# A change to a kernel

A Trainium2 kernel in raw Bass for eight cores. Each change is traced through the code before it is run; then its result is given, and at the end why.

## The inputs

From the reference program:

~~~python
D_MODEL = 1024
BATCH = 8
SEQ = 2048
DEPTH = 1
EPS = 1e-6
MLA_HEADS = 8
MLA_NOPE = 64
MLA_ROPE = 32
MLA_VDIM = 64
MLA_Q_RANK = 384
MLA_KV_RANK = 256
MLA_QK = MLA_NOPE + MLA_ROPE
MLA_WIDTH = MLA_HEADS * MLA_VDIM
ROPE_THETA = 10000.0
Q_BLOCK = 128
GLA_HEADS = 4
GLA_DK = D_MODEL // 2
GLA_DV = D_MODEL
GLA_HK = GLA_DK // GLA_HEADS
GLA_HV = GLA_DV // GLA_HEADS
GLA_GATE_RANK = 16
GLA_GATE_NORM = 16.0
GLA_CHUNK = 64
SPLITS = (MLA_Q_RANK, MLA_KV_RANK, MLA_ROPE, MLA_WIDTH,
          GLA_DK, GLA_DK, GLA_DV, GLA_GATE_RANK, GLA_DV,
          D_MODEL, D_MODEL)
D_IN = sum(SPLITS)
def setup_inputs(seed: int = 0) -> dict:
    key = jax.random.key(seed)
    ks = jax.random.split(key, 20)
    def w(k, shape, fan_in):
        return jax.random.normal(k, shape, jnp.float32) * fan_in ** -0.5
    def gain(k, shape):
        return 1.0 + 0.02 * jax.random.normal(k, shape, jnp.float32)
    x = jax.random.normal(ks[0], (BATCH, SEQ, D_MODEL), jnp.float32)
    positions = (jnp.arange(SEQ, dtype=jnp.int32)[None, :]
                 + jax.random.randint(ks[1], (BATCH, 1), 0, 64, dtype=jnp.int32))
    return {
        'x': x,
        'positions': positions,
        'g_in': gain(ks[2], (DEPTH, D_MODEL)),
        'w_in': w(ks[3], (DEPTH, D_MODEL, D_IN), D_MODEL),
        'g_q': gain(ks[4], (DEPTH, MLA_Q_RANK)),
        'w_uq': w(ks[5], (DEPTH, MLA_Q_RANK, MLA_HEADS * MLA_QK), MLA_Q_RANK),
        'g_kv': gain(ks[6], (DEPTH, MLA_KV_RANK)),
        'w_ukv': w(ks[7], (DEPTH, MLA_KV_RANK, MLA_HEADS * (MLA_NOPE + MLA_VDIM)), MLA_KV_RANK),
        'w_gla_gate': w(ks[8], (DEPTH, GLA_GATE_RANK, GLA_DK), GLA_GATE_RANK),
        'b_gla_gate': 0.01 * jax.random.normal(ks[9], (DEPTH, GLA_DK), jnp.float32),
        'g_gla': gain(ks[10], (DEPTH, GLA_HV)),
        'w_proj_mla': w(ks[11], (DEPTH, MLA_WIDTH, D_MODEL), MLA_WIDTH),
        'w_proj_gla': w(ks[12], (DEPTH, GLA_DV, D_MODEL), GLA_DV),
        'w_out': w(ks[13], (DEPTH, D_MODEL, D_MODEL), D_MODEL),
        'g_final': gain(ks[14], (D_MODEL,)),
    }
~~~

## The kernel

This version passes the check below. Parts that the changes do not touch are left out, as marked.

~~~python
import math
import numpy as np
import concourse.bass as bass
import concourse.mybir as mybir
from concourse.bass_utils import run_bass_kernel_spmd
F32 = mybir.dt.float32
BF16 = mybir.dt.bfloat16
I32 = mybir.dt.int32
AF = mybir.ActivationFunctionType
ALU = mybir.AluOpType
DSZ = {F32: 4, BF16: 2, I32: 4}
S = 2048
D = 1024
NT = 16
NC4 = 4
EPS = 1e-6
DIN = 6320
C_CQ, C_CKV, C_KR, C_ZM, C_QG, C_KG, C_VG, C_ALR, C_ZG, C_GM, C_GG = (
    0, 384, 640, 672, 1184, 1696, 2208, 3232, 3248, 4272, 5296)
NXB = 4
NPT = 3
UNITS = 40
SCALE = 96.0 ** -0.5
TWO_PI = 2 * math.pi
C1 = 6.28125
C2 = TWO_PI - C1
class Arena:
    def __init__(self, nc, nbytes):
        self.t = nc.alloc_sbuf_tensor("arena", [128, nbytes // 4], F32)
        self.nbytes = nbytes
        self.top = 0
        self.views = {F32: self.t}
    def at(self, off, dtype, n):
        sz = DSZ[dtype]
        assert off % 4 == 0 and off + n * sz <= self.nbytes, ("SBUF arena overflow", off, n * sz, self.nbytes)
        if dtype not in self.views:
            self.views[dtype] = self.t.bitcast(dtype)
        return self.views[dtype][:, off // sz: off // sz + n]
    def tile(self, dtype, n, align=64):
        off = (self.top + align - 1) // align * align
        self.top = off + n * DSZ[dtype]
        return self.at(off, dtype, n)
class Banks:
    def __init__(self, nc):
        self.full = [nc.alloc_semaphore(f"bank{b}_full") for b in range(8)]
        self.drained = [nc.alloc_semaphore(f"bank{b}_drained") for b in range(8)]
        self.n_full = [0] * 8
        self.n_drained = [0] * 8
        self.of = {}
    def take(self, key, b, drains=1, fills=1):
        before = self.n_drained[b]
        self.n_full[b] += fills
        self.n_drained[b] += drains
        self.of[key] = (b, self.n_full[b], before, self.n_drained[b])
class Engine:
    def __init__(self, e):
        self.e = e
        self.seen = {}
    def wait_ge(self, sem, value):
        if value > self.seen.get(sem.name, 0):
            self.seen[sem.name] = value
            self.e.wait_ge(sem, value)
def r3(ap, a):
    return ap.rearrange("p (a b) -> p a b", a=a)
def k3(dram2d):
    return dram2d.rearrange("(kc p) n -> p kc n", p=128)
PIECES = {"lat": 8, "sm": 8, "X1": 3, "X2": 3, "q": 3, "k": 2, "v": 4, "qg": 8, "kg": 8}
def group(key):
    n = PIECES[key[0]]
    return [("F", key, k) for k in range(n)]
def order_front():
    def quarters(c):
        q0 = group(("lat", c, 0)) + group(("lat", c, 1)) + [("ones", c, 0)]
        if c > 0:
            q0 += group(("k", 0, c - 1)) + group(("v", 0, c - 1))
        q0 += group(("lat", c, 2))
        q1 = [("ones", c, 1)] + group(("sm", c)) + [("ones", c, 2)] + group(("lat", c, 3))
        q2 = group(("lat", c, 4)) + [("ones", c, 3)]
        q3 = [("ones", c, 4)]
        if c < 3:
            q2 += group(("X1", c)) + group(("X2", c))
            q3 += group(("q", 0, c))
        return [q0, q1, q2, q3]
    out = [("rtr", 0, 0), ("rtr", 0, 1), ("xs", 0), ("xs", 1)]
    for t in range(NT):
# ... lines 86 to 93 left out
    for part in quarters(3):
        out += part
    return out
def attention_units():
    return [(p, c, hh, k) for p in range(4) for c in range(NC4) for hh in range(2) for k in range(2 * c + 2)]
N_QKG = (6, 7, 7, 12)
def order_attention():
    units = attention_units()
    qkg = [(w, l, c) for c in range(NC4) for l in range(4) for w in ("qg", "kg")]
    out = []
    fill, done, cost, total = [], 0, 0.0, 1.0
    def weight(u):
        p, c, hh, k = units[u]
        return 0.6 + 0.6 if k == 2 * c + 1 else 1.0
    for u in range(len(units) + 2):
        if u < len(units):
            if u % UNITS == 0:
# ... lines 111 to 119 left out
                groups += mine
                out += fill[done:]
                fill, done, cost = [f for g in groups for f in group(g)], 0, 0.0
                total = sum(weight(v) for v in range(u, u + UNITS))
            out.append(("S", u))
        if u >= 2:
            out.append(("PV", u - 2))
        if u < len(units):
            cost += weight(u)
            until = min(len(fill), int(math.ceil(len(fill) * cost / total)))
            out += fill[done:until]
            done = until
    return out
def order_gates():
    chains = [(c, l) for c in range(NC4) for l in range(4)]
    out = []
    for i in range(2 * NT):
        out.append(("vg", i // 2, i % 2))
        if i % 2 == 0:
            j = i // 2
            out += [("gate",) + chains[j], ("gexp",) + chains[j], ("gln",) + chains[j], ("scan",) + chains[j]]
            if j > 0:
                out += [("gexps",) + chains[j - 1], ("gmul",) + chains[j - 1]]
    out += [("gexps",) + chains[-1], ("gmul",) + chains[-1]]
    return out
def order_gla():
    zg = [("zg", m, c) for c in range(NC4) for m in range(8)]
# ... lines 147 to 150 left out
    for i in range(2 * NT + 3):
# ... lines 152 to 160 left out
        if 0 <= i - 3 < 2 * NT:
            out.append(("st2b", i - 3))
    return out + groups[done:]
def order_merge():
    return [(which, m, c) for which in ("ym", "yg") for m in range(8) for c in range(NC4)]
def build_program():
    nc = bass.Bass("TRN2", target_bir_lowering=False)
    def din(name, shape, dt=F32):
        return nc.dram_tensor(name, shape, dt, kind="ExternalInput").ap()
    x_d = din("x", [S, D])
    pos_d = din("pos", [128, NT], I32)
    gin_d = din("g_in", [1, D])
    win_d = din("w_in", [D, DIN])
    wsm_d = din("w_small", [D, 128])
    gq_d = din("g_q", [128, 3])
    wuq_d = din("w_uq", [384, 768])
    gkv_d = din("g_kv", [128, 2])
    wukv_d = din("w_ukv", [256, 1024])
    wgg_d = din("w_gla_gate", [16, 512])
    bgg_d = din("b_gla_gate", [128, 4])
    ggla_d = din("g_gla", [128, 2])
    wpm_d = din("w_proj_mla", [512, D])
    wpg_d = din("w_proj_gla", [D, D])
    wout_d = din("w_out", [D, D])
    gfin_d = din("g_final", [1, D])
    out_d = nc.dram_tensor("out", [S, D], F32, kind="ExternalOutput").ap()
    A = Arena(nc, 212736)
    psum = nc.alloc_psum_tensor("psum", [128, 4096], F32)
    psum_b = psum.bitcast(BF16)
    B = Banks(nc)
    def bank(i):
        return psum[:, i * 512:(i + 1) * 512]
    def bank2(i):
        return r3(psum[:, i * 512:(i + 2) * 512], 2)
    def bank_b(i):
        return psum_b[:, i * 1024:(i + 1) * 1024]
    hT = r3(A.tile(BF16, 8 * S), 8)
    slots = [A.tile(BF16, 4096) for _ in range(4)]
    off_oT = (A.top + 63) // 64 * 64
    oT = r3(A.tile(BF16, 4 * S), 4)
    junk = A.tile(BF16, D)
    ident_b = A.tile(BF16, 128)
    ident_f = A.tile(F32, 128)
    ones_b = A.tile(BF16, 128)
    maskb = A.tile(BF16, 128)
    mask01 = A.tile(BF16, 128)
    eps_t = A.tile(F32, 1)
    mhalf = A.tile(F32, 2)
    lnq_t = A.tile(F32, 1)
    sign_t = A.tile(F32, 1)
    gq_t = A.tile(F32, 3)
    gkv_t = A.tile(F32, 2)
    ggl_t = A.tile(F32, 2)
    nbg_t = A.tile(F32, 4)
    dec = r3(A.tile(F32, 4 * NT), 4)
    posi = A.tile(I32, NT)
    posf = A.tile(F32, NT)
    freqrow = A.tile(F32, 16)
    st0 = A.tile(F32, 3 * NT)
    ss4 = [A.tile(F32, 6) for _ in range(2)]
    iota_i = junk.bitcast(I32)[:, 0:128]
    base = (A.top + 63) // 64 * 64
    o_Q, o_V, o_PT, o_rc, o_K = 0, 16384, 28672, 34816, 38912
    o_cq, o_ckv, o_QR, o_wuq, o_wukv, o_qg, o_kg, o_end = 55296, 67584, 75776, 83968, 88576, 92672, 109056, 125440
    assert base + o_end <= A.nbytes, (base + o_end, A.nbytes)
    def at(off, dtype, n):
        return A.at(base + off, dtype, n)
    Qall = r3(at(o_Q, BF16, 4 * S), 4)
    alr = at(o_Q, F32, S)[96:128, :]
    wga = at(o_Q + 8192, F32, 512)[96:128, :]
    V = [r3(at(o_V + 6144 * i, BF16, NT * 192), NT) for i in range(2)]
    PT = [r3(at(o_PT + 2048 * i, BF16, 1024), 2) for i in range(NPT)]
    rc = [at(o_rc + 2048 * i, F32, 512) for i in range(2)]
    Kall = r3(at(o_K, BF16, 4 * S), 4)
    cqT = r3(at(o_cq, BF16, 3 * S), 3)
    ckvT = r3(at(o_ckv, BF16, 2 * S), 2)
    QR = [at(o_QR + 4096 * i, BF16, S) for i in range(2)]
    wuq = r3(at(o_wuq, BF16, 3 * 768), 3)
    wukv = r3(at(o_wukv, BF16, 2 * 1024), 2)
# ... lines 240 to 249 left out
    krt = [slots[i].bitcast(F32)[:, 1536:2048] for i in range(2)]
    xs = [at(o_qg + 4096 * i, F32, D) for i in range(NXB)]
    xn = [at(o_kg + 2048 * i, BF16, D) for i in range(2)]
    gin_bc = at(o_kg + 4096, F32, D)
    ropet = [at(o_kg + 8192 + 2048 * i, F32, 512) for i in range(4)]
    gA = [at(o_K + 2048 * i, F32, 512) for i in range(2)]
    gB = [at(o_K + 4096 + 2048 * i, F32, 512) for i in range(2)]
    gC = [at(o_K + 8192 + 2048 * i, F32, 512) for i in range(2)]
    rmask = at(o_K + 12288, F32, 512)
    kstt = [r3(at(o_K + 14336 + 512 * i, BF16, 256), 2) for i in range(2)]
    junk2 = [at(o_K + 15360 + 512 * i, BF16, 256) for i in range(2)]
    zu = [at(o_K + 1024 * i, BF16, 512) for i in range(3)]
    vg = r3(at(o_cq, BF16, NT * 1024), NT)
    Sbf = [[r3(at(o_wukv + 2048 * p + 1024 * i, BF16, 512), 2) for i in range(2)] for p in range(2)]
    zgT = r3(at(0, BF16, 8 * S), 8)
    Sst = [r3(at(32768 + 2048 * p, F32, 512), 2) for p in range(2)]
    AmT = [r3(at(36864 + 512 * i, BF16, 256), 2) for i in range(2)]
    kstT = [r3(at(37888 + 512 * i, BF16, 256), 2) for i in range(2)]
    ogn = [junk[:, 512 * i:512 * (i + 1)] for i in range(2)]
    mT = r3(at(o_qg, BF16, 8 * S), 8)
    woutb = r3(at(o_K, BF16, 8 * D), 8)
    yt = [at(32768 + 2048 * i, F32, 512) for i in range(2)]
    yu = [at(36864 + 1024 * i, BF16, 512) for i in range(2)]
    xf = [at(o_cq + 4096 * i, F32, D) for i in range(NXB)]
    oout = [at(o_cq + 16384 + 4096 * i, F32, D) for i in range(2)]
    gfin_bc = at(o_cq + 24576, F32, D)
    slots.append(at(o_cq + 28672, BF16, 4096))
    fst = st0
    UN = attention_units()
    FRONT, ATTN, GATES, GLA, MERGE = order_front(), order_attention(), order_gates(), order_gla(), order_merge()
    NU = len(UN)
    def unit_n0(u):
        p, c, hh, k = UN[u]
        return 256 if k == 2 * c + 1 else 0
    def block_of(u):
        p, c, hh, k = UN[u]
        return (p * NC4 + c) * 2 + hh
    def block_ends(u):
        p, c, hh, k = UN[u]
        return k == 2 * c + 1
    n_lat = n_misc = 0
    for st in FRONT + ATTN:
        if st[0] == "xt":
            B.take(st, 2 + st[1] % 2)
        elif st[0] == "rtr":
            B.take(st, n_misc % 2)
            n_misc += 1
        elif st[0] == "ones" and st[2] in (2, 4):
            B.take(st, 7)
        elif st[0] == "F" and st[2] == 0:
            if st[1][0] in ("lat", "sm"):
                B.take(st[1], 4 + n_lat % 3)
                n_lat += 1
            else:
                B.take(st[1], n_misc % 2)
                n_misc += 1
        elif st[0] == "S":
            B.take(st, 2 + 2 * (st[1] % 2))
        elif st[0] == "PV" and block_ends(st[1]):
            n = block_of(st[1])
            B.take(("O", n), 6 + n % 2, fills=0)
    evac = {}
    for st in GATES:
        if st[0] == "vg":
            B.take(st, len(evac) % 3)
            evac[st] = ("dve", "act")[len(evac) % 2]
        elif st[0] == "gate":
            B.take(st, 3 + (st[1] * 4 + st[2]) % 4)
    n_z = 0
    for st in GLA:
# ... lines 320 to 322 left out
        elif st[0] == "st0":
            B.take(("A", st[1]), 0)
            if st[1] // 2 < NT - 1:
                B.take(("kt", st[1]), 2)
        elif st[0] == "st1":
            B.take(("o", st[1]), 3 + st[1] % 2)
            if st[1] // 2 < NT - 1:
                B.take(("ps", st[1]), 5)
        elif st[0] == "st2b":
            B.take(("ot", st[1]), 6)
    for n, st in enumerate(MERGE):
        B.take(("y",) + st, (n % 2) * 2)
        B.take(("g",) + st, (n % 2) * 2 + 1)
    for t in range(NT):
        for hf in range(2):
            B.take(("f", t, hf), 4 + hf + 2 * (t % 2))
    sem = nc.alloc_semaphore
    d_cq = [sem(f"d_cq{j}") for j in range(3)]
    d_ckv, d_sm = sem("d_ckv"), sem("d_sm")
    d_slot = [sem(f"d_slot{i}") for i in range(5)]
    d_wuq, d_wukv = sem("d_wuq"), sem("d_wukv")
    n_loads = [0] * 5
    W = {}
    def load(name, slot, dram, c0, ncols, kcn, after):
        n_loads[slot] += 1
        W[name] = (slot, n_loads[slot], r3(slots[slot][:, 0:kcn * ncols], kcn), k3(dram)[:, :, c0:c0 + ncols], after)
    load("qg", 2, win_d, C_QG, 512, 8, None)
    load("kg", 3, win_d, C_KG, 512, 8, None)
    load("vg0", 0, win_d, C_VG, 512, 8, ("lat", 3, 2))
    load("vg1", 1, win_d, C_VG + 512, 512, 8, ("lat", 3, 4))
    load("zg0", 2, win_d, C_ZG, 512, 8, ("qg", 3, 3))
    load("zg1", 3, win_d, C_ZG + 512, 512, 8, ("kg", 3, 3))
    load("zm", 0, win_d, C_ZM, 512, 8, ("vg", NT - 1, 0))
    load("wpm", 1, wpm_d, 0, 1024, 4, ("vg", NT - 1, 1))
    load("gm0", 2, win_d, C_GM, 512, 8, ("zg", 3, 3))
    load("gm1", 3, win_d, C_GM + 512, 512, 8, ("zg", 7, 3))
    load("pg0", 4, wpg_d, 0, 512, 8, None)
    load("gg0", 0, win_d, C_GG, 512, 8, ("zm", 3, 3))
    load("pg1", 1, wpg_d, 512, 512, 8, ("y", "ym", 7, 3))
    load("gg1", 2, win_d, C_GG + 512, 512, 8, ("g", "ym", 3, 3))
    wcq = r3(slots[0][:, 0:8 * 384], 8)
    wckv = r3(slots[1][:, 0:2048], 8)
    wsm = r3(slots[1][:, 2048:3072], 8)
    g_const, v_const, g_vones, g_gcon = sem("g_const"), sem("v_const"), sem("g_vones"), sem("g_gcon")
    d_xs = [sem(f"d_xs{i}") for i in range(NXB)]
    d_gin, d_pos, d_small = sem("d_gin"), sem("d_pos"), sem("d_small")
    a_xss, a_xln, a_xrs, v_xn = sem("a_xss"), sem("a_xln"), sem("a_xrs"), sem("v_xn")
    v_ang, a_sin = sem("v_ang"), sem("a_sin")
    a_sq, p_ones, a_lln, a_lrs = sem("a_sq"), sem("p_ones"), sem("a_lln"), sem("a_lrs")
    g_w, g_lq, v_lkv = sem("g_w"), sem("g_lq"), sem("v_lkv")
    v_kr1, v_kr, g_qr = sem("v_kr1"), sem("v_kr"), sem("g_qr")
    d_k0 = [sem(f"d_k0_{c}") for c in range(NC4)]
    d_q0 = [sem(f"d_q0_{c}") for c in range(NC4)]
    d_k1 = sem("d_k1")
    d_q = [None] + [sem(f"d_q{p}") for p in range(1, 4)]
    p_pv, a_rln, a_rc = sem("p_pv"), sem("a_rln"), sem("a_rc")
    d_wga, d_gla = sem("d_wga"), sem("d_gla")
    a_gexp, a_gln, v_scan, a_dec, a_gB, a_gC = (
        sem("a_gexp"), sem("a_gln"), sem("v_scan"), sem("a_dec"), sem("a_gB"), sem("a_gC"))
    v_qmul, v_kmul = sem("v_qmul"), sem("v_kmul")
    v_kst, a_sbf, a_oss, g_oms, g_ors = sem("v_kst"), sem("a_sbf"), sem("a_oss"), sem("g_oms"), sem("g_ors")
    v_zm, g_wg, v_yu, v_mT = sem("v_zm"), sem("g_wg"), sem("v_yu"), sem("v_mT")
    d_gfin = sem("d_gfin")
    d_wout = [sem("d_wout0"), sem("d_wout1")]
    d_xf = [sem(f"d_xf{i}") for i in range(NXB)]
    a_fss, a_fln, a_frs, v_oo = sem("a_fss"), sem("a_fln"), sem("a_frs"), sem("v_oo")
    d_out = [sem("d_out0"), sem("d_out1")]
    def full(key):
        b, n, _, _ = B.of[key]
        return B.full[b], n
    def drained(key):
        b, _, _, after = B.of[key]
        return B.drained[b], after
    LAST_O = [("O", 30), ("O", 31)]
    LAST_OT = ("ot", 2 * NT - 1)
    def sp_program(engine):
        e = Engine(engine)
        def load_x(t):
            engine.dma_start(out=xs[t % NXB], in_=x_d[t * 128:(t + 1) * 128, :]).then_inc(d_xs[t % NXB], 16)
        engine.dma_start(out=posi, in_=pos_d).then_inc(d_pos, 16)
        load_x(0)
        engine.dma_start(out=gin_bc, in_=gin_d.to_broadcast([128, D])).then_inc(d_gin, 16)
        for t in range(1, NXB):
            load_x(t)
        engine.dma_start(out=gq_t, in_=gq_d).then_inc(d_small, 16)
        engine.dma_start(out=gkv_t, in_=gkv_d).then_inc(d_small, 16)
# ... lines 409 to 411 left out
        for c in range(NC4):
            sl = slice(c * 512, (c + 1) * 512)
            e.wait_ge(v_kr, c + 1)
            for hf in range(2):
                engine.dma_start(out=Kall[64 + 16 * hf:80 + 16 * hf, 0:2, sl], in_=krope[32 * hf:32 * hf + 16, sl].unsqueeze(1).to_broadcast([16, 2, 512])).then_inc(d_k0[c], 16)
            if c < 3:
                e.wait_ge(g_qr, 2 * c + 2)
                for h in range(2):
                    for hf in range(2):
                        engine.dma_start(out=Qall[64 + 16 * hf:80 + 16 * hf, h, sl], in_=QR[hf][16 * h:16 * h + 16, sl]).then_inc(d_q0[c], 16)
        e.wait_ge(*full(("rtr", 3, 0)))
        e.wait_ge(*full(("rtr", 3, 1)))
        for hf in range(2):
            engine.dma_start(out=Kall[64 + 16 * hf:80 + 16 * hf, 2:4, :], in_=krope[32 * hf:32 * hf + 16, :].unsqueeze(1).to_broadcast([16, 2, S])).then_inc(d_k1, 16)
        e.wait_ge(g_qr, 8)
        sl = slice(3 * 512, 4 * 512)
        for h in range(2):
            for hf in range(2):
                engine.dma_start(out=Qall[64 + 16 * hf:80 + 16 * hf, h, sl], in_=QR[hf][16 * h:16 * h + 16, sl]).then_inc(d_q0[3], 16)
        e.wait_ge(g_gcon, 1)
        engine.dma_start(out=wga[16:32, :], in_=wgg_d).then_inc(d_wga, 16)
        engine.dma_start(out=nbg_t, in_=bgg_d).then_inc(d_gla, 16)
        engine.dma_start(out=ggl_t, in_=ggla_d).then_inc(d_gla, 16)
        for p in range(1, 4):
            if p >= 2:
                e.wait_ge(p_pv, UNITS * (p - 1))
            for h in range(2 * p, 2 * p + 2):
                for hf in range(2):
                    engine.dma_start(out=Qall[64 + 16 * hf:80 + 16 * hf, h % 4, :], in_=QR[hf][16 * h:16 * h + 16, :]).then_inc(d_q[p], 16)
        e.wait_ge(*drained(LAST_OT))
        engine.dma_start(out=gfin_bc, in_=gfin_d.to_broadcast([128, D])).then_inc(d_gfin, 16)
# ... lines 443 to 452 left out
    def pool_program(engine):
        e = Engine(engine)
        TT = engine.tensor_tensor
        def load_slot(name):
            slot, _, dst, src, after = W[name]
            if after is not None:
                e.wait_ge(*full(after))
            engine.dma_start(out=dst, in_=src).then_inc(d_slot[slot], 16)
        engine.iota(iota_i, [[1, 128]], base=0, channel_multiplier=-1).then_inc(g_const, 1)
        for j in range(16):
            fj = float(np.float32(10000.0) ** np.float32(-j / 16.0))
            engine.memset(freqrow[:, j:j + 1], fj).then_inc(g_const, 1)
        for j in range(3):
            engine.dma_start(out=wcq[:, :, j * 128:(j + 1) * 128], in_=k3(win_d)[:, :, C_CQ + j * 128:C_CQ + (j + 1) * 128]).then_inc(d_cq[j], 16)
        engine.dma_start(out=wsm, in_=k3(wsm_d)).then_inc(d_sm, 16)
        engine.memset(eps_t, EPS).then_inc(g_const, 1)
        engine.memset(ones_b, 1.0).then_inc(g_const, 1)
        engine.memset(mhalf, -0.5).then_inc(g_const, 1)
        engine.memset(lnq_t, math.log(128.0 ** -0.5)).then_inc(g_const, 1)
        engine.memset(sign_t, 1.0).then_inc(g_const, 1)
        e.wait_ge(g_const, 22)
        engine.memset(sign_t[0:16, :], -1.0).then_inc(g_const, 1)
        engine.dma_start(out=wckv, in_=k3(win_d)[:, :, C_CKV:C_CKV + 256]).then_inc(d_ckv, 16)
        engine.memset(V[0][:, :, 64:128], 1.0).then_inc(g_vones, 1)
        def rotate(c):
            sl = slice(c * 512, (c + 1) * 512)
            e.wait_ge(*drained(("X1", c)))
            e.wait_ge(*drained(("X2", c)))
            TT(out=QR[0][:, sl], in0=ropet[0], in1=ropet[1], op=ALU.subtract).then_inc(g_qr, 1)
            TT(out=QR[1][:, sl], in0=ropet[2], in1=ropet[3], op=ALU.add).then_inc(g_qr, 1)
# ... lines 483 to 487 left out
            elif st == ("ones", 0, 1):
                e.wait_ge(d_small, 32)
                e.wait_ge(d_wuq, 16)
                TT(out=wuq, in0=wuq, in1=gq_t.unsqueeze(2).to_broadcast([128, 3, 768]), op=ALU.mult).then_inc(g_w, 1)
                e.wait_ge(d_wukv, 16)
                TT(out=wukv, in0=wukv, in1=gkv_t.unsqueeze(2).to_broadcast([128, 2, 1024]), op=ALU.mult).then_inc(g_w, 1)
            elif st == ("xt", 12):
                e.wait_ge(v_xn, 12)
                load_slot("qg")
                load_slot("kg")
            elif st[0] == "ones" and st[2] == 2:
                _, c, _ = st
                e.wait_ge(a_lrs, 2 * c + 1)
                for j in range(3):
                    e.wait_ge(*drained(("lat", c, j)))
                    sl = cqT[:, j, c * 512:(c + 1) * 512]
                    TT(out=sl, in0=sl, in1=rtmp[1], op=ALU.mult).then_inc(g_lq, 1)
            elif st[0] == "F" and st[1][0] == "X2" and st[2] == 2:
                rotate(st[1][1])
        e.wait_ge(v_kr, 4)
        e.wait_ge(*full(("ones", 3, 4)))
        e.wait_ge(v_lkv, 8)
        e.wait_ge(g_lq, 12)
        engine.memset(V[1][:, :, 64:128], 1.0).then_inc(g_vones, 1)
        load_slot("vg0")
        load_slot("vg1")
        e.wait_ge(*full(("rtr", 3, 0)))
        e.wait_ge(*full(("rtr", 3, 1)))
        e.wait_ge(g_vones, 2)
        engine.memset(wga, 0.0).then_inc(g_gcon, 1)
        e.wait_ge(g_gcon, 1)
        rotate(3)
        e.wait_ge(d_gla, 32)
        engine.tensor_scalar(out=nbg_t, in0=nbg_t, scalar1=-1.0, scalar2=None, op0=ALU.mult).then_inc(g_gcon, 1)
        load_slot("zg0")
        load_slot("zg1")
        e.wait_ge(p_pv, NU)
        engine.memset(rmask, 1.0).then_inc(g_gcon, 1)
        e.wait_ge(g_gcon, 3)
        engine.memset(r3(rmask, 4)[:, :, 0:1], 0.0).then_inc(g_gcon, 1)
        load_slot("zm")
        load_slot("wpm")
        for u in range(2 * NT):
            ss = ss4[u % 2]
            if u == 28:
                load_slot("gm0")
            e.wait_ge(a_oss, 2 * u + 2)
            engine.tensor_scalar(out=ss[:, 2:4], in0=ss[:, 0:2], scalar1=1.0 / 256, scalar2=EPS, op0=ALU.mult, op1=ALU.add).then_inc(g_oms, 1)
            e.wait_ge(g_oms, u + 1)
            TT(out=ss[:, 4:6], in0=ss[:, 2:4], in1=mhalf[:, 0:2], op=ALU.pow).then_inc(g_ors, 1)
        load_slot("gm1")
        e.wait_ge(*drained(LAST_OT))
        load_slot("pg0")
        load_slot("gg0")
        def gains(name):
            slot, n, w, _, _ = W[name]
            e.wait_ge(d_slot[slot], 16 * n)
            for par in range(2):
                half = w.rearrange("p (k two) n -> p k two n", two=2)[:, :, par, :]
                engine.tensor_scalar(out=half, in0=half, scalar1=ggl_t[:, par:par + 1], scalar2=None, op0=ALU.mult).then_inc(g_wg, 1)
        gains("pg0")
        e.wait_ge(v_zm, 16)
        for hf in range(2):
            engine.dma_start(out=woutb[:, :, hf * 512:(hf + 1) * 512], in_=k3(wout_d)[:, :, hf * 512:(hf + 1) * 512]).then_inc(d_wout[hf], 16)
        load_slot("gg1")
        load_slot("pg1")
        gains("pg1")
    def pe_program(engine):
        e = Engine(engine)
        def bank_free(key):
            b, _, before, _ = B.of[key]
            e.wait_ge(B.drained[b], before)
            return b
        def evacuated(key):
            e.wait_ge(*drained(key))
        def weights(name):
            slot, n, w, _, _ = W[name]
            e.wait_ge(d_slot[slot], 16 * n)
            return w
        def last_of(key, mm):
            mm.then_inc(full(key)[0], 1)
        def hT_ready(c):
            for t in range(4 * c, 4 * c + 4):
                evacuated(("xt", t))
# ... lines 572 to 624 left out
        for st in FRONT:
            if st[0] == "rtr":
                _, g, idx = st
                e.wait_ge(v_const, 2)
                e.wait_ge(a_sin, idx + 1)
                b = bank_free(st)
# ... lines 631 to 634 left out
            elif st[0] == "xt":
# ... lines 636 to 638 left out
                for kc in range(8):
                    mm = engine.transpose(out=bank_b(b)[:, kc * 128:(kc + 1) * 128], in_=xn[t % 2][:, kc * 128:(kc + 1) * 128], identity=ident_b)
                last_of(st, mm)
            elif st[0] == "F":
                piece(st[1], st[2])
            elif st[0] == "ones":
                _, c, j = st
                fin = ("ones", c, 2 if j < 3 else 4)
                b = B.of[fin][0]
                e.wait_ge(g_const, 23)
                e.wait_ge(a_sq, 5 * c + j + 1)
                if j in (0, 3):
                    bank_free(fin)
                mm = engine.matmul(bank(b), lhsT=ones_b, rhs=sq[n_ones % 4], start=(j in (0, 3)), stop=(j in (2, 4)))
                n_ones += 1
                mm.then_inc(B.full[b] if j in (2, 4) else p_ones, 1)
        for st in ATTN:
            if st[0] == "S":
                u = st[1]
                p, c, hh, k2 = UN[u]
                i = (2 * p + hh) % 4
                b = bank_free(st)
                if u < 2:
                    evacuated(("xt", NT - 1))
                    for cc, j in ((3, 2), (3, 3), (3, 4)):
                        evacuated(("lat", cc, j))
                    evacuated(("sm", 3))
                evacuated(("q", p, c))
                if p == 0:
                    e.wait_ge(d_q0[c], 64)
                else:
                    e.wait_ge(d_q[p], 64)
                for m in range(2):
                    kt = 2 * k2 + m
                    j = kt - 4 * c
                    n0 = 128 * j if j > 0 else 0
                    evacuated(("k", p, kt // 4))
                    if p == 0:
                        e.wait_ge(d_k0[kt // 4], 32)
                    else:
                        e.wait_ge(d_k1, 32)
                    mm = engine.matmul(bank(b + m)[:, n0:512], lhsT=Kall[0:96, i, kt * 128:(kt + 1) * 128], rhs=Qall[0:96, i, c * 512 + n0:(c + 1) * 512], start=True, stop=(j < 0))
                    if j >= 0:
                        mm = engine.matmul(bank(b + m)[:, n0:n0 + 128], lhsT=ident_b, rhs=maskb, start=False, stop=True)
                last_of(st, mm)
            elif st[0] == "PV":
                u = st[1]
                p, c, hh, k2 = UN[u]
                n = block_of(u)
                evacuated(("S", u))
                e.wait_ge(g_vones, 1 if p % 2 == 0 else 2)
                b = B.of["O", n][0]
                if k2 == 0:
                    bank_free(("O", n))
                for m in range(2):
                    kt = 2 * k2 + m
                    j = kt - 4 * c
                    n0 = 128 * j if j > 0 else 0
                    evacuated(("v", p, kt // 4))
                    mm = engine.matmul(bank(b)[:, n0:512], lhsT=V[p % 2][:, kt, 64 * hh:64 * hh + 128], rhs=PT[u % NPT][:, m, n0:512], start=(kt == 0), stop=(kt == 4 * c + 3))
                mm.then_inc(p_pv, 1)
            else:
                piece(st[1], st[2])
        for st in GATES:
            if st[0] == "vg":
                _, t, hp = st
                w = weights(("vg0", "vg1")[hp])
                b = bank_free(st)
                for kc in range(8):
                    mm = engine.matmul(bank(b), lhsT=hT[:, kc, t * 128:(t + 1) * 128], rhs=w[:, kc, :], start=(kc == 0), stop=(kc == 7))
                last_of(st, mm)
            elif st[0] == "gate":
                _, c, l = st
                e.wait_ge(d_wga, 16)
                evacuated(("sm", c))
                b = bank_free(st)
                last_of(st, engine.matmul(bank(b), lhsT=wga[:, l * 128:(l + 1) * 128], rhs=alr[:, c * 512:(c + 1) * 512], start=True, stop=True))
        for st in GLA:
            if st[0] in ("zg", "zm"):
                _, m, c = st
                w = weights("zm" if st[0] == "zm" else ("zg0", "zg1")[m // 4])
                b = bank_free(st)
                for kc in range(8):
                    mm = engine.matmul(bank(b), lhsT=w[:, kc, (m % 4) * 128:(m % 4 + 1) * 128], rhs=hT[:, kc, c * 512:(c + 1) * 512], start=(kc == 0), stop=(kc == 7))
                last_of(st, mm)
            elif st[0] == "st0":
# ... lines 725 to 730 left out
                for l in range(2):
                    mm = engine.matmul(bank(b)[:, l * 128:(l + 1) * 128], lhsT=kgT[:, 2 * p + l, tb], rhs=qgT[:, 2 * p + l, tb], start=True, stop=True)
                last_of(("A", u), mm)
                if t < NT - 1:
                    e.wait_ge(v_kst, u + 1)
                    b = bank_free(("kt", u))
                    for l in range(2):
                        mm = engine.transpose(out=bank_b(b)[:, l * 128:(l + 1) * 128], in_=kstT[u % 2][:, l, :], identity=ident_b)
                    last_of(("kt", u), mm)
            elif st[0] == "st1":
                u = st[1]
# ... lines 742 to 748 left out
                for l in range(2):
                    o_ap = bank(b)[:, l * 256:(l + 1) * 256]
                    h = 2 * p + l
                    mm = engine.matmul(o_ap, lhsT=AmT[u % 2][:, l, :], rhs=vg[:, t, h * 256:(h + 1) * 256], start=True, stop=(t == 0))
                    if t > 0:
                        mm = engine.matmul(o_ap, lhsT=qgT[:, h, tb], rhs=Sbf[p][t % 2][:, l, :], start=False, stop=True)
                last_of(("o", u), mm)
                if t < NT - 1:
                    evacuated(("kt", u))
                    b = bank_free(("ps", u))
                    for l in range(2):
                        h = 2 * p + l
                        mm = engine.matmul(bank(b)[:, l * 256:(l + 1) * 256], lhsT=kstt[u % 2][:, l, :], rhs=vg[:, t, h * 256:(h + 1) * 256], start=True, stop=True)
                    last_of(("ps", u), mm)
            elif st[0] == "st2b":
# ... lines 764 to 766 left out
                for kc in range(4):
                    mm = engine.transpose(out=bank_b(b)[:, kc * 128:(kc + 1) * 128], in_=ogn[u % 2][:, kc * 128:(kc + 1) * 128], identity=ident_b)
                last_of(("ot", u), mm)
        for st in MERGE:
# ... lines 771 to 776 left out
                e.wait_ge(v_zm, 16)
                for kc in range(4):
                    mm = engine.matmul(bank(b), lhsT=w[:, kc, m * 128:(m + 1) * 128], rhs=oT[:, kc, sl], start=(kc == 0), stop=(kc == 3))
            else:
                w = weights(("pg0", "pg1")[m // 4])
                e.wait_ge(g_wg, 2 * (m // 4) + 2)
                evacuated(LAST_OT)
                for kc in range(8):
                    mm = engine.matmul(bank(b), lhsT=w[:, kc, cols], rhs=zgT[:, kc, sl], start=(kc == 0), stop=(kc == 7))
            last_of(("y",) + st, mm)
            wg = weights((("gm0", "gm1") if which == "ym" else ("gg0", "gg1"))[m // 4])
            b = bank_free(("g",) + st)
            for kc in range(8):
                mm = engine.matmul(bank(b), lhsT=wg[:, kc, cols], rhs=hT[:, kc, sl], start=(kc == 0), stop=(kc == 7))
            last_of(("g",) + st, mm)
        for t in range(NT):
            e.wait_ge(v_mT, 28 + t // 4 + 1)
            for hf in range(2):
                e.wait_ge(d_wout[hf], 16)
                b = bank_free(("f", t, hf))
                for kc in range(8):
                    mm = engine.matmul(bank(b), lhsT=mT[:, kc, t * 128:(t + 1) * 128], rhs=woutb[:, kc, hf * 512:(hf + 1) * 512], start=(kc == 0), stop=(kc == 7))
                last_of(("f", t, hf), mm)
    def act_program(engine):
        e = Engine(engine)
        def filled(key):
            e.wait_ge(*full(key))
            return B.of[key][0]
        def evacuated(key):
            e.wait_ge(*drained(key))
        e.wait_ge(v_ang, 11)
        for idx in range(2):
            src = r3(ang[1][:, idx * 256:(idx + 1) * 256], NT).unsqueeze(2).to_broadcast([128, NT, 8, 16])
            engine.activation(out=rep[idx].rearrange("p (t h f) -> p t h f", t=NT, h=8), in_=src, func=AF.Sin).then_inc(a_sin, 1)
        e.wait_ge(v_const, 4)
        e.wait_ge(g_const, 23)
        n_sq = 0
        for st in FRONT:
            if st[0] == "xs":
                t = st[1]
                ss, ln, rs = (st0[:, 3 * t + k:3 * t + k + 1] for k in range(3))
                e.wait_ge(d_xs[t % NXB], 16 * (t // NXB + 1))
                engine.activation(out=junk, in_=xs[t % NXB], func=AF.Square, accum_out=ss).then_inc(a_xss, 1)
                e.wait_ge(a_xss, t + 1)
                engine.activation(out=ln, in_=ss, func=AF.Ln, scale=1.0 / D, bias=eps_t).then_inc(a_xln, 1)
                e.wait_ge(a_xln, t + 1)
                engine.activation(out=rs, in_=ln, func=AF.Exp, scale=-0.5).then_inc(a_xrs, 1)
            elif st[0] == "xc":
                t = st[1]
                b = filled(("xt", t))
                engine.activation(out=hT[:, :, t * 128:(t + 1) * 128], in_=r3(bank_b(b), 8), func=AF.Copy).then_inc(B.drained[b], 1)
            elif st[0] == "F" and st[1][0] == "lat" and st[2] == 7:
                _, c, j = st[1]
                b = filled(st[1])
                if n_sq >= 4:
                    cc, jj = divmod(n_sq - 4, 5)
                    if jj in (2, 4):
                        e.wait_ge(*full(("ones", cc, jj)))
                    else:
                        e.wait_ge(p_ones, 3 * cc + (0, 1, 1, 2, 2)[jj] + 1)
                engine.activation(out=sq[n_sq % 4], in_=bank(b), func=AF.Square).then_inc(a_sq, 1)
                n_sq += 1
                if j >= 3:
                    engine.activation(out=ckvT[:, j - 3, c * 512:(c + 1) * 512], in_=bank(b), func=AF.Copy).then_inc(B.drained[b], 1)
            elif st[0] == "ones" and st[2] in (2, 4):
                _, c, j = st
                b = filled(st)
                i = 0 if j == 2 else 2
                engine.activation(out=rtmp[i], in_=bank(b), func=AF.Ln, scale=1.0 / (384.0 if j == 2 else 256.0), bias=eps_t).then_inc(B.drained[b], 1)
# ... lines 846 to 850 left out
        for st in ATTN:
            if st[0] == "S":
                u = st[1]
                n0 = unit_n0(u)
                b = filled(st)
                if u >= NPT:
                    e.wait_ge(p_pv, u - NPT + 1)
                elif u == 0:
                    e.wait_ge(v_lkv, 8)
                    e.wait_ge(g_lq, 12)
                engine.activation(out=PT[u % NPT][:, :, n0:512], in_=bank2(b)[:, :, n0:512], func=AF.Exp, scale=SCALE).then_inc(B.drained[b], 1)
            elif st[0] == "PV" and block_ends(st[1]):
                u = st[1]
                b = B.of["O", n_o][0]
                slo = 64 if UN[u][2] == 0 else 0
                k = n_o % 2
                if n_o == 0:
# ... lines 868 to 877 left out
        e.wait_ge(p_pv, NU)
        e.wait_ge(g_gcon, 2)
        for st in GATES:
            if st[0] == "vg" and evac[st] == "act":
# ... lines 882 to 908 left out
        for st in GLA:
# ... lines 910 to 919 left out
            elif st[0] == "st0":
                u = st[1]
                if u // 2 < NT - 1:
                    b = filled(("kt", u))
                    if u >= 2:
                        filled(("ps", u - 2))
# ... lines 926 to 941 left out
        evacuated(LAST_OT)
        for n, st in enumerate(MERGE):
            b = filled(("g",) + st)
            engine.activation(out=yt[n % 2], in_=bank(b), func=AF.Tanh, scale=0.5).then_inc(B.drained[b], 1)
# ... lines 946 to 954 left out
    def dve_program(engine):
        e = Engine(engine)
        def filled(key):
            e.wait_ge(*full(key))
            return B.of[key][0]
        def evacuated(key):
            e.wait_ge(*drained(key))
        TT, TS, STT, CP = engine.tensor_tensor, engine.tensor_scalar, engine.scalar_tensor_tensor, engine.tensor_copy
        e.wait_ge(g_const, 17)
        e.wait_ge(d_pos, 16)
        CP(out=posf, in_=posi).then_inc(v_ang, 1)
        e.wait_ge(v_ang, 1)
        TT(out=r3(ang[0][:, 0:256], NT), in0=posf.unsqueeze(2).to_broadcast([128, NT, 16]), in1=freqrow.unsqueeze(1).to_broadcast([128, NT, 16]), op=ALU.mult).then_inc(v_ang, 1)
        e.wait_ge(v_ang, 2)
        TS(out=ang[0][:, 256:512], in0=ang[0][:, 0:256], scalar1=math.pi / 2, scalar2=None, op0=ALU.add).then_inc(v_ang, 1)
        e.wait_ge(v_ang, 3)
        TS(out=ang_i[2], in0=ang[0], scalar1=1.0 / TWO_PI, scalar2=None, op0=ALU.mult).then_inc(v_ang, 1)
        e.wait_ge(v_ang, 4)
        CP(out=ang[3], in_=ang_i[2]).then_inc(v_ang, 1)
        e.wait_ge(v_ang, 5)
        STT(out=ang[1], in0=ang[3], scalar=-C1, in1=ang[0], op0=ALU.mult, op1=ALU.add).then_inc(v_ang, 1)
        e.wait_ge(v_ang, 6)
        STT(out=ang[0], in0=ang[3], scalar=-C2, in1=ang[1], op0=ALU.mult, op1=ALU.add).then_inc(v_ang, 1)
        e.wait_ge(v_ang, 7)
        TS(out=ang[2], in0=ang[0], scalar1=math.pi, scalar2=-TWO_PI, op0=ALU.is_gt, op1=ALU.mult)
        TS(out=ang[3], in0=ang[0], scalar1=-math.pi, scalar2=TWO_PI, op0=ALU.is_lt, op1=ALU.mult).then_inc(v_ang, 1)
        e.wait_ge(v_ang, 8)
        TT(out=ang[1], in0=ang[0], in1=ang[2], op=ALU.add).then_inc(v_ang, 1)
        e.wait_ge(v_ang, 9)
        TT(out=ang[0], in0=ang[1], in1=ang[3], op=ALU.add).then_inc(v_ang, 1)
        e.wait_ge(v_ang, 10)
        TS(out=ang[1], in0=ang[0], scalar1=math.pi, scalar2=-math.pi, op0=ALU.min, op1=ALU.max).then_inc(v_ang, 1)
        TS(out=ident_f, in0=iota_i, scalar1=0, scalar2=None, op0=ALU.is_equal).then_inc(v_const, 1)
        e.wait_ge(v_const, 1)
        CP(out=ident_b, in_=ident_f).then_inc(v_const, 1)
        TS(out=maskb, in0=iota_i, scalar1=0, scalar2=-30000.0, op0=ALU.is_lt, op1=ALU.mult).then_inc(v_const, 1)
        TS(out=mask01, in0=iota_i, scalar1=0, scalar2=None, op0=ALU.is_ge).then_inc(v_const, 1)
        def piece_done(key):
            kind = key[0]
            if kind == "X2":
                c = key[1]
                sl = slice(c * 512, (c + 1) * 512)
                if c > 0:
                    e.wait_ge(g_qr, 2 * c)
                b = filled(("X1", c))
                TT(out=ropet[0], in0=bank(b), in1=cosT[:, sl], op=ALU.mult)
                TT(out=ropet[3], in0=bank(b), in1=sinT[:, sl], op=ALU.mult).then_inc(B.drained[b], 1)
                b = filled(("X2", c))
                TT(out=ropet[1], in0=bank(b), in1=sinT[:, sl], op=ALU.mult)
                TT(out=ropet[2], in0=bank(b), in1=cosT[:, sl], op=ALU.mult).then_inc(B.drained[b], 1)
            elif kind in ("q", "k"):
                _, p, c = key
                sl = slice(c * 512, (c + 1) * 512)
                if p >= 2:
                    e.wait_ge(p_pv, UNITS * (p - 1))
                dst = Qall if kind == "q" else Kall
                i = 2 * (p % 2)
                b = filled(key)
                CP(out=dst[0:64, i, sl], in_=bank(b)[0:64, :])
                CP(out=dst[0:64, i + 1, sl], in_=bank(b)[64:128, :]).then_inc(B.drained[b], 1)
            elif kind == "v":
                _, p, c = key
                e.wait_ge(g_vones, 1 + p % 2)
                if p >= 2:
                    e.wait_ge(p_pv, UNITS * (p - 1))
                b = filled(key)
                dst = V[p % 2][:, 4 * c:4 * c + 4, :].rearrange("p t (s e) -> p t s e", s=3)[:, :, 0:3:2, :]
                CP(out=dst, in_=bank(b).rearrange("p (t s e) -> p t s e", t=4, s=2)).then_inc(B.drained[b], 1)
            elif kind in ("qg", "kg"):
                _, l, c = key
                b = filled(key)
                if kind == "kg":
                    e.wait_ge(g_qr, 8)
                dst = qgT if kind == "qg" else kgT
                CP(out=dst[:, l, c * 512:(c + 1) * 512], in_=bank(b)).then_inc(B.drained[b], 1)
# ... lines 1030 to 1074 left out
        for st in ATTN:
            if st[0] == "PV" and block_ends(st[1]):
                p, c, hh, k2 = UN[st[1]]
                vlo, slo = (0, 64) if hh == 0 else (64, 0)
                b = B.of["O", n_o][0]
                e.wait_ge(a_rc, n_o + 1)
                TT(out=oT[vlo:vlo + 64, p, c * 512:(c + 1) * 512], in0=bank(b)[vlo:vlo + 64, :], in1=rc[n_o % 2][slo:slo + 64, :], op=ALU.mult).then_inc(B.drained[b], 1)
                n_o += 1
            elif st[0] == "F" and st[2] == PIECES[st[1][0]] - 1:
                piece_done(st[1])
        e.wait_ge(g_gcon, 4)
        for st in GATES:
            if st[0] == "vg" and evac[st] == "dve":
# ... lines 1088 to 1106 left out
        for st in GLA:
# ... lines 1108 to 1113 left out
            elif st[0] == "st0":
# ... lines 1115 to 1117 left out
                if t < NT - 1:
                    e.wait_ge(a_dec, 4 * (t // 4) + 2 * p + 2)
                    e.wait_ge(v_kmul, 4 * (t // 4) + 2 * p + 2)
                    if u >= 2:
                        filled(("kt", u - 2))
                    TT(out=kstT[u % 2], in0=kgT[:, 2 * p:2 * p + 2, tb], in1=dec[:, 2 * p:2 * p + 2, t:t + 1].to_broadcast([128, 2, 128]), op=ALU.mult).then_inc(v_kst, 1)
                b = filled(("A", u))
# ... lines 1125 to 1149 left out
            elif st[0] == "st2b":
# ... lines 1151 to 1157 left out
                TT(out=zsl, in0=r3(bank_b(b)[:, 0:512], 4), in1=zsl, op=ALU.mult).then_inc(B.drained[b], 1)
        for n, st in enumerate(MERGE):
            which, m, c = st
            sl = slice(c * 512, (c + 1) * 512)
# ... lines 1162 to 1184 left out
    with nc.Block() as block:
# ... lines 1186 to 1189 left out
        block.sync(sp_program)
    return nc
_NC_CACHE = {}
def kernel(x, positions, g_in, w_in, g_q, w_uq, g_kv, w_ukv, w_gla_gate, b_gla_gate,
# ... lines 1194 to 1227 left out
    _NC_CACHE["last"] = res
    return np.stack([np.asarray(r["out"], dtype=np.float32) for r in res.results], axis=0)
~~~

## The check

Each version is built for the chip and then run in the instruction-level simulator with its race detector on. The run must end, and the outputs must be finite and agree with the reference within bounds. A version can fail by a data race, a semaphore race, a deadlock, NaN or inf, wrong values, a read of memory that it has not written, or a refusal by the build. The simulator fills memory that was never written with NaN and refuses most reads of bytes that still belong to an earlier tile. The race detector takes semaphore waits and drains, with what follows from them, as order. Queue order serves between TensorE's matmuls and transposes, except in the row-tile case below; on another engine it does not order a compute instruction's write after an earlier compute instruction's read, whatever the distance. It also counts as data races, when nothing orders them, two engines on one PSUM bank and 32-partition quadrant, reads included; two matmuls from different row tiles of one tiling mode into one bank and quadrant; and two Pool instructions in which different Q7 cores both read or both write the same 16 partitions, the cores being counted from each operand's start partition. A wait on an engine's compute instruction covers its earlier compute instructions. Most reads of SBUF or PSUM bytes last written under another tensor's name are refused, padding included.

## Change 1, to the kernel above

~~~diff
--- before.py
+++ after.py
@@ -202,7 +202,6 @@
     ident_b = A.tile(BF16, 128)
     ident_f = A.tile(F32, 128)
     ones_b = A.tile(BF16, 128)
-    maskb = A.tile(BF16, 128)
     mask01 = A.tile(BF16, 128)
     eps_t = A.tile(F32, 1)
     mhalf = A.tile(F32, 2)
@@ -281,6 +280,8 @@
     def unit_n0(u):
         p, c, hh, k = UN[u]
         return 256 if k == 2 * c + 1 else 0
+    def n_diag(u):
+        return sum(1 for p, c, hh, k in UN[:u + 1] if k >= 2 * c)
     def block_of(u):
         p, c, hh, k = UN[u]
         return (p * NC4 + c) * 2 + hh
@@ -363,7 +364,7 @@
     wcq = r3(slots[0][:, 0:8 * 384], 8)
     wckv = r3(slots[1][:, 0:2048], 8)
     wsm = r3(slots[1][:, 2048:3072], 8)
-    g_const, v_const, g_vones, g_gcon = sem("g_const"), sem("v_const"), sem("g_vones"), sem("g_gcon")
+    g_const, v_const, g_vones, g_gcon, g_sel = sem("g_const"), sem("v_const"), sem("g_vones"), sem("g_gcon"), sem("g_sel")
     d_xs = [sem(f"d_xs{i}") for i in range(NXB)]
     d_gin, d_pos, d_small = sem("d_gin"), sem("d_pos"), sem("d_small")
     a_xss, a_xln, a_xrs, v_xn = sem("a_xss"), sem("a_xln"), sem("a_xrs"), sem("v_xn")
@@ -520,6 +521,13 @@
         e.wait_ge(d_gla, 32)
         engine.tensor_scalar(out=nbg_t, in0=nbg_t, scalar1=-1.0, scalar2=None, op0=ALU.mult).then_inc(g_gcon, 1)
         load_slot("zg0")
+        for u, (p, c, hh, k2) in enumerate(UN):
+            if k2 >= 2 * c:
+                e.wait_ge(*drained(("S", u)))
+                for m in range(2):
+                    n0 = 128 * (2 * k2 + m - 4 * c)
+                    blk = PT[u % NPT][:, m, n0:n0 + 128]
+                    engine.affine_select(out=blk, in_=blk, pattern=[[1, 128]], compare_op=ALU.is_ge, fill=0.0, base=0, channel_multiplier=-1).then_inc(g_sel, 1)
         load_slot("zg1")
         e.wait_ge(p_pv, NU)
         engine.memset(rmask, 1.0).then_inc(g_gcon, 1)
@@ -677,15 +685,15 @@
                         e.wait_ge(d_k0[kt // 4], 32)
                     else:
                         e.wait_ge(d_k1, 32)
-                    mm = engine.matmul(bank(b + m)[:, n0:512], lhsT=Kall[0:96, i, kt * 128:(kt + 1) * 128], rhs=Qall[0:96, i, c * 512 + n0:(c + 1) * 512], start=True, stop=(j < 0))
-                    if j >= 0:
-                        mm = engine.matmul(bank(b + m)[:, n0:n0 + 128], lhsT=ident_b, rhs=maskb, start=False, stop=True)
+                    mm = engine.matmul(bank(b + m)[:, n0:512], lhsT=Kall[0:96, i, kt * 128:(kt + 1) * 128], rhs=Qall[0:96, i, c * 512 + n0:(c + 1) * 512], start=True, stop=True)
                 last_of(st, mm)
             elif st[0] == "PV":
                 u = st[1]
                 p, c, hh, k2 = UN[u]
                 n = block_of(u)
                 evacuated(("S", u))
+                if n_diag(u) > n_diag(u - 1):
+                    e.wait_ge(g_sel, 2 * n_diag(u))
                 e.wait_ge(g_vones, 1 if p % 2 == 0 else 2)
                 b = B.of["O", n][0]
                 if k2 == 0:
@@ -808,7 +816,7 @@
         for idx in range(2):
             src = r3(ang[1][:, idx * 256:(idx + 1) * 256], NT).unsqueeze(2).to_broadcast([128, NT, 8, 16])
             engine.activation(out=rep[idx].rearrange("p (t h f) -> p t h f", t=NT, h=8), in_=src, func=AF.Sin).then_inc(a_sin, 1)
-        e.wait_ge(v_const, 4)
+        e.wait_ge(v_const, 3)
         e.wait_ge(g_const, 23)
         n_sq = 0
         for st in FRONT:
@@ -987,7 +995,6 @@
         TS(out=ident_f, in0=iota_i, scalar1=0, scalar2=None, op0=ALU.is_equal).then_inc(v_const, 1)
         e.wait_ge(v_const, 1)
         CP(out=ident_b, in_=ident_f).then_inc(v_const, 1)
-        TS(out=maskb, in0=iota_i, scalar1=0, scalar2=-30000.0, op0=ALU.is_lt, op1=ALU.mult).then_inc(v_const, 1)
         TS(out=mask01, in0=iota_i, scalar1=0, scalar2=None, op0=ALU.is_ge).then_inc(v_const, 1)
         def piece_done(key):
             kind = key[0]
~~~

### Trace

1. The hunks, in order.
- `maskb` (256 bytes per partition) is removed from the arena.
- `n_diag(u)` is added; it counts units with `k >= 2 * c` up to `u`.
- Semaphore `g_sel` is added.
- Pool gets a loop between `load_slot("zg0")` and `load_slot("zg1")`: for each diagonal unit, a wait on `drained(("S", u))` and two `affine_select` in place on `PT[u % NPT]`, each incrementing `g_sel`.
- PE: the score matmul always has `stop=True`, and the mask matmul from `ident_b` and `maskb` is gone (banks 2 to 5).
- PE: `PV` of a diagonal unit waits for `g_sel >= 2 * n_diag(u)`.
- ACT waits `v_const` 3 instead of 4.
- DVE loses the write of `maskb` and its increment.

2. `maskb`. Its printed readers were the removed matmul only. The tiles behind it move down 256 bytes, a multiple of 64, so the arena shrinks and nothing overflows. This closes.

3. `v_const`. DVE's increments are now `ident_f` 1, `ident_b` 2, `mask01` 3. Could ACT's Square overwrite `junk`, which holds `iota_i`, too early? The last reader of `iota_i` is `mask01`, increment 3, and ACT waits for 3. PE's `e.wait_ge(v_const, 2)` still means `ident_b`. Closed.

4. Mask arithmetic. In a block, partition is key index and column is query index. `base=0, channel_multiplier=-1, pattern=[[1, 128]]` gives column minus partition, kept where `is_ge` 0, so a key later than the query becomes 0. The old `maskb` put -30000 where `iota_i < 0`, with the same iota. For `k2 = 2c`, n0 is 0 and 128; for `k2 = 2c + 1`, it is 256 and 384. These equal the `n0` from which the PV matmul reads. The values agree.

5. Operands of the new instruction. `blk` is 128 partitions by 128 bf16 in SBUF, and the engine is Pool. The Trainium skill's PSUM page bars GpSimd from PSUM only, and this touches none. The two selects of a unit write different columns, and each Q7 core keeps its own 16 partitions. No legality fault is seen.

6. Order on `PT`. The ACT Exp increments `B.drained[b]`, Pool waits for that, PE waits for `g_sel`, and ACT reuses the slot only after `p_pv >= u - 2`. At u = 0: drained S 0, `g_sel` 2, PV 0. At u = 3, ACT waits for `p_pv` 1 and reuses slot 0. Data order is complete if Pool reaches the loop in time.

7. Counts. `UN` has 4 * 2 * (2 + 4 + 6 + 8) = 160 units. Diagonal units are 4 * 4 * 2 * 2 = 64, so `g_sel` ends at 128. Unit 0 is (0,0,0,0), with k = 0 >= 0, so `n_diag(0) = 1` and PV 0 waits for 2. `n_diag(-1)` uses `UN[:0]`, giving 0, so the test is true. Unit 1 is (0,0,0,1), and PV 1 waits for 4. A middle unit, 40 = (1,0,0,0), comes after 16 diagonal units and waits for 34. The last, 159, waits for 128.

8. When does Pool reach the loop? Directly before it stands `load_slot("zg0")`. Its table entry is `load("zg0", 2, win_d, C_ZG, 512, 8, ("qg", 3, 3))`, and `load_slot` does `e.wait_ge(*full(after))` before the DMA. Pool therefore stops until PE has finished the group ("qg", 3, 3), and with it everything written after that line, the selects included.

9. When does PE produce ("qg", 3, 3)? `order_attention` builds `qkg` over c, then l, then ("qg", "kg"), so (qg, l=3, c=3) is entry 30 of 0 to 31. `N_QKG = (6, 7, 7, 12)` adds to 32 over the four stretches of 40 units; entry 30 falls in the last stretch, u from 120. Lines 111 to 119, which form `mine`, are partly left out, so the exact place is not shown.

10. Does the left-out part matter? PV 0 is appended at u = 2, after S 0, S 1, their share of fill, and S 2. The shares follow `cost / total`: after units 0 and 1 cost is 1.0 + 1.2 = 2.2. In 40 units there are 8 of weight 1.2 and 32 of 1.0, so total is 41.6 and about 5 percent of the first fill is out. For entry 30 of 32 to be in that share, the printed quotas would have to be ignored and the order reversed. The printed constants point to far later.

11. The wait value. `full` returns the bank and its `n_full` at that take. The group is taken in the FRONT + ATTN walk on bank 0 or 1. Each fill of these banks is incremented by PE in program order, and the skill's TensorE page states that matmuls complete in program order. The count is not met before the group itself has finished.

12. The chain. PE holds at PV 0 for `g_sel >= 2`. Only Pool's loop increments `g_sel`. Pool is held at `zg0` for the bank's full count, whose remaining increments PE issues after PV 0. Neither wait can be met. ACT stops at S 3 for `p_pv` 1, and DVE at its next missing drain.

13. A second, earlier hold on Pool: `rotate(3)` waits for `drained(("X1", 3))`. The printed `quarters` gives X1 and X2 only for `c < 3`, so they appear to lie in the attention fill. Lines left out hide their place; the finding does not need it.

14. Before the change Pool could wait at `zg0` freely, since no PV then depended on Pool work placed behind that load. Nothing on the way to PV 0 (FRONT, S 0 to S 2, Exp 0 to 2) shows an earlier race or wrong read from the changed lines.

15. Weighing. The cycle PE (PV 0) to Pool (`zg0`) to PE (("qg", 3, 3)) holds on every schedule, since both streams are fixed in order. No race or value fault is met before it. The forecast is a deadlock at the first PV.

Verdict before the run: it deadlocks (chance of passing: 3 in 100).

### Result

The version deadlocked.

~~~text
DeadlockException: Deadlock detected!
simulate(): machine quiescent with 5 timeline(s) still parked — deadlock:
  Core 0: PE waits for PL, PL waits for PE.
  Core 0: PE is stuck at I-614 (EventSemaphore, just before kernel.py:706): g_sel (Sem132) is 0 and must be >= 2. PL I-8124 (TensorScalarAffineSelect, kernel.py:530) would add 1, but comes 3 instructions after I-8121, where PL is stuck; 127 more instructions would add to it.
  Core 0: PL is stuck at I-8121 (EventSemaphore, just before kernel.py:461): bank0_full (Sem100) is 13 and must be >= 48. PE I-631 (Matmult, kernel.py:615) would add 1, but comes 17 instructions after I-614, where PE is stuck; 109 more instructions would add to it.
  Core 0: SP is stuck at I-8552 (EventSemaphore, just before kernel.py:441): p_pv (Sem168) is 0 and must be >= 40. PE I-617 (Matmult, kernel.py:706) would add 1, but comes 3 instructions after I-614, where PE is stuck; 159 more instructions would add to it.
  Core 0: ACT is stuck at I-5002 (EventSemaphore, just before kernel.py:869): bank4_full (Sem104) is 9 and must be >= 10. PE I-623 (Matmult, kernel.py:688) would add 1, but comes 9 instructions after I-614, where PE is stuck; 106 more instructions would add to it.
  Core 0: DVE is stuck at I-6734 (EventSemaphore, just before kernel.py:1088): a_rc (Sem170) is 0 and must be >= 1. ACT I-5013 (Activation, kernel.py:884) would add 1, but comes 11 instructions after I-5002, where ACT is stuck; 31 more instructions would add to it.
~~~

## Trying a fix

Steps 8 to 12 found it: PE holds on g_sel, 0 of 2, and PL at load_slot's wait, bank0_full 13 of 48, three instructions before the first select. The selects must come ahead of load_slot("zg0"), whose data no PV reads; moving PE's fill would not suit its order.

~~~diff
--- before.py
+++ after.py
@@ -521,5 +521,4 @@
         e.wait_ge(d_gla, 32)
         engine.tensor_scalar(out=nbg_t, in0=nbg_t, scalar1=-1.0, scalar2=None, op0=ALU.mult).then_inc(g_gcon, 1)
-        load_slot("zg0")
         for u, (p, c, hh, k2) in enumerate(UN):
             if k2 >= 2 * c:
@@ -529,4 +528,5 @@
                     blk = PT[u % NPT][:, m, n0:n0 + 128]
                     engine.affine_select(out=blk, in_=blk, pattern=[[1, 128]], compare_op=ALU.is_ge, fill=0.0, base=0, channel_multiplier=-1).then_inc(g_sel, 1)
+        load_slot("zg0")
         load_slot("zg1")
         e.wait_ge(p_pv, NU)
~~~

Pool already passed rotate(3) and the d_gla wait with PE at PV 0, so it now reaches the selects. Each select needs only its own S drained, and ACT's reuse of PT follows the PV. Both zg loads still precede GLA, and no count or space changes. The remaining risk is a left-out wait for v_const 4, or a fault in the select that the deadlock hid; both look unlikely. Chance of passing: 86 in 100.

The patched version passed the check.

The run confirms that the selects complete and that the counts and values hold; it was not run on a chip. The patch cures the fault and drops no wait. It gives up one overlap: before the change the `zg0` load could start once ("qg", 3, 3) was filled, in attention; it now starts behind the selects of unit 159, and GLA is its first printed reader. The sentence that the selects must come ahead of `load_slot("zg0")` holds only for those that PE waits for before it finishes ("qg", 3, 3); the later ones could have stayed behind the load. The forecast's possible wait for `v_const` 4 was a guess at left-out lines; nothing waited in vain.

## Why change 1 failed

The deciding rule comes from the code and the message: an engine stops at an unmet wait, and what follows it in its stream does not run. Before the change no `PV` needed the Pool work behind `load_slot("zg0")`, so that wait could stay unmet far into attention. A chip would hang too: the Trainium skill's page on debugging hangs names unsatisfiable semaphore waits as a cause. Not run on a chip.

The trace in hindsight. The forecast of a deadlock was right. Steps 8 to 11 and the cycle in step 12 decided it, and step 7's end of `g_sel` at 128 matches the message (I-8124 plus 127 more).

Step 12 is false in "ACT stops at S 3 for `p_pv` 1": ACT waits for `bank4_full` >= 10, at 9. Eight "lat" and "sm" fills plus S 1 make 9, so it waits for S 3's own fill, before its `p_pv` wait. "DVE at its next missing drain" is also false: DVE waits for `a_rc` >= 1.

Step 13's "second, earlier hold" is false; it rested on left-out lines. Pool reached I-8121, behind `rotate(3)`, so that wait had been met. The patched version keeps it in front of the selects and passes.

Steps 9 and 10 leaned on the left-out forming of `mine`; 13 of 48 settles that doubt.

To carry over. When a change makes PE wait for new work on Pool, list every wait that stands before that work in Pool's stream, the ones inside `load_slot` included, and check that the increments each one needs, from PE or from an engine that itself depends on PE, can all come without PE passing the new wait.
